# GLA mixer tail: last V/R projections split over two slots, transpose-bank switch moved later, and the output projection's weights loaded into `H_hi` in three column pieces

A Trainium2 kernel in raw Bass, reviewed for correctness before it was run.

## The reference

~~~python
import jax, jax.numpy as jnp
from jax import lax
import numpy as np
import math
D_MODEL = 1024
BATCH = 1
SEQ = 2048
DEPTH = 2
N_META = 16
N_MIXERS = 2
N_CONV_LAYERS = (DEPTH + 1) // 2
N_GLA_LAYERS = DEPTH // 2
DN_ALPHA = (2 * DEPTH) ** 0.25
DN_BETA = (8 * DEPTH) ** -0.25
LN_EPS = 1e-5
RMS_EPS = 1e-6
CONV_CH = D_MODEL
CONV_TAPS = 31
CONV_IN = 3 * CONV_CH
GLA_HEADS = 4
GLA_DK = D_MODEL // 2
GLA_DV = D_MODEL
GLA_HK = GLA_DK // GLA_HEADS
GLA_HV = GLA_DV // GLA_HEADS
GLA_GATE_RANK = 16
GLA_TAU = 16.0
GLA_CHUNK = 64
GLA_IN = 2 * GLA_DK + 2 * GLA_DV + GLA_GATE_RANK
def layer_norm(x, g, b):
    xf = x.astype(jnp.float32)
    mu = jnp.mean(xf, axis=-1, keepdims=True)
    xc = xf - mu
    var = jnp.mean(xc * xc, axis=-1, keepdims=True)
    y = xc * lax.rsqrt(var + LN_EPS) * g.astype(jnp.float32) + b.astype(jnp.float32)
    return y.astype(x.dtype)
def conformer_mixer(h, w_in, b_in, w_dw, b_dw, norm_g, norm_b, w_out, b_out):
    u = h @ w_in + b_in
    a, ga, z = jnp.split(u, 3, axis=-1)
    glu = a * jax.nn.sigmoid(ga)
    c = lax.conv_general_dilated(
        glu, w_dw[:, None, :].astype(glu.dtype), window_strides=(1,),
        padding=[(CONV_TAPS - 1, 0)], dimension_numbers=('NWC', 'WIO', 'NWC'),
        feature_group_count=CONV_CH) + b_dw
    c = jax.nn.silu(layer_norm(c, norm_g, norm_b))
    return (c * jax.nn.silu(z)) @ w_out + b_out
def _gla_chunk_step(S, inp):
    qc, kc, vc, gc = inp
    bc = jnp.cumsum(gc, axis=1)
    o_inter = jnp.einsum('bthd,bhde->bthe', qc * jnp.exp(bc), S)
    causal = jnp.tril(jnp.ones((GLA_CHUNK, GLA_CHUNK), dtype=bool))
    diff = bc[:, :, None] - bc[:, None, :]
    decay = jnp.exp(jnp.where(causal[None, :, :, None, None], diff, -jnp.inf))
    att = jnp.einsum('bthd,bshd,btshd->bhts', qc, kc, decay)
    o_intra = jnp.einsum('bhts,bshe->bthe', att, vc)
    b_last = bc[:, -1]
    S_new = jnp.exp(b_last)[..., None] * S + jnp.einsum(
        'bshd,bshe->bhde', kc * jnp.exp(b_last[:, None] - bc), vc)
    return S_new, o_inter + o_intra
def gla_mixer(h, w_in, w_a2, b_a, norm_g, w_out):
    B, L, _ = h.shape
    u = h @ w_in
    q, k, v, r, a1 = jnp.split(
        u, [GLA_DK, 2 * GLA_DK, 2 * GLA_DK + GLA_DV, 2 * GLA_DK + 2 * GLA_DV], axis=-1)
    glog = jax.nn.log_sigmoid((a1 @ w_a2 + b_a).astype(jnp.float32)) / GLA_TAU
    pad = GLA_CHUNK - N_META
    n_chunks = (L + pad) // GLA_CHUNK
    def prep(t, hd):
        t = jnp.pad(t.astype(jnp.float32), ((0, 0), (pad, 0), (0, 0)))
        return t.reshape(B, n_chunks, GLA_CHUNK, GLA_HEADS, hd).transpose(1, 0, 2, 3, 4)
    qs = prep(q, GLA_HK) * (GLA_HK ** -0.5)
    ks = prep(k, GLA_HK)
    vs = prep(v, GLA_HV)
    gs = prep(glog, GLA_HK)
    S0 = jnp.zeros((B, GLA_HEADS, GLA_HK, GLA_HV), jnp.float32)
    _, o = lax.scan(_gla_chunk_step, S0, (qs, ks, vs, gs))
    o = o.transpose(1, 0, 2, 3, 4).reshape(B, n_chunks * GLA_CHUNK, GLA_HEADS, GLA_HV)[:, pad:]
    o = o * lax.rsqrt(jnp.mean(o * o, axis=-1, keepdims=True) + RMS_EPS) * norm_g.astype(jnp.float32)
    o = o.reshape(B, L, GLA_DV).astype(h.dtype)
    return (o * jax.nn.silu(r)) @ w_out
def first_inputs(seed: int = 0) -> dict:
    key = jax.random.key(seed)
    ks = jax.random.split(key, 20)
    nrm = jax.random.normal
    f32 = jnp.float32
    Lc, Lg = N_CONV_LAYERS, N_GLA_LAYERS
    return {
        "x": nrm(ks[0], (BATCH, SEQ, D_MODEL), f32),
        "meta": nrm(ks[1], (N_META, D_MODEL), f32),
        "conv_w_in": nrm(ks[2], (Lc, D_MODEL, CONV_IN), f32) * D_MODEL ** -0.5,
        "conv_b_in": nrm(ks[3], (Lc, CONV_IN), f32) * 0.02,
        "conv_w_dw": nrm(ks[4], (Lc, CONV_TAPS, CONV_CH), f32) * CONV_TAPS ** -0.5,
        "conv_b_dw": nrm(ks[5], (Lc, CONV_CH), f32) * 0.02,
        "conv_norm_g": 1.0 + 0.02 * nrm(ks[6], (Lc, CONV_CH), f32),
        "conv_norm_b": nrm(ks[7], (Lc, CONV_CH), f32) * 0.02,
        "conv_w_out": nrm(ks[8], (Lc, CONV_CH, D_MODEL), f32) * (CONV_CH ** -0.5 * DN_BETA),
        "conv_b_out": nrm(ks[9], (Lc, D_MODEL), f32) * 0.02,
        "gla_w_in": nrm(ks[10], (Lg, D_MODEL, GLA_IN), f32) * D_MODEL ** -0.5,
        "gla_w_a2": nrm(ks[11], (Lg, GLA_GATE_RANK, GLA_DK), f32) * GLA_GATE_RANK ** -0.5,
        "gla_b_a": nrm(ks[12], (Lg, GLA_DK), f32) * 0.02,
        "gla_norm_g": 1.0 + 0.02 * nrm(ks[13], (Lg, GLA_HV), f32),
        "gla_w_out": nrm(ks[14], (Lg, GLA_DV, D_MODEL), f32) * (GLA_DV ** -0.5 * DN_BETA),
        "post_ln_g": 1.0 + 0.02 * nrm(ks[15], (DEPTH, D_MODEL), f32),
        "post_ln_b": nrm(ks[16], (DEPTH, D_MODEL), f32) * 0.02,
    }
def first_block(x, meta, conv_w_in, conv_b_in, conv_w_dw, conv_b_dw, conv_norm_g, conv_norm_b,
              conv_w_out, conv_b_out, gla_w_in, gla_w_a2, gla_b_a, gla_norm_g, gla_w_out,
              post_ln_g, post_ln_b):
    B = x.shape[0]
    h = jnp.concatenate(
        [jnp.broadcast_to(meta[None].astype(x.dtype), (B, N_META, D_MODEL)), x], axis=1)
    for i in range(DEPTH):
        j = i // N_MIXERS
        if i % N_MIXERS == 0:
            y = conformer_mixer(h, conv_w_in[j], conv_b_in[j], conv_w_dw[j], conv_b_dw[j],
                                conv_norm_g[j], conv_norm_b[j], conv_w_out[j], conv_b_out[j])
        else:
            y = gla_mixer(h, gla_w_in[j], gla_w_a2[j], gla_b_a[j], gla_norm_g[j], gla_w_out[j])
        h = layer_norm(DN_ALPHA * h + y, post_ln_g[i], post_ln_b[i])
    return h[:, N_META:]
DEPTH_2 = 1
D_MIX = D_MODEL
D_ATTN = D_MIX // 2
D_POOL = D_MIX - D_ATTN
HEAD_DIM = 64
N_Q_HEADS = D_ATTN // HEAD_DIM
N_KV_HEADS = 2
Q_PER_KV = N_Q_HEADS // N_KV_HEADS
D_KV = N_KV_HEADS * HEAD_DIM
WINDOW = 128
BLOCK = 128
N_BUCKETS = 32
MAX_DISTANCE = 128
POOL_WINDOWS = (2, 4, 8, 16)
N_POOL_GROUPS = len(POOL_WINDOWS)
POOL_GROUP = D_POOL // N_POOL_GROUPS
D_IN = 2 * D_ATTN + 2 * D_KV + 2 * D_POOL
EPS = 1e-6
NEG = -1e30
def rmsnorm(x, g):
    xf = x.astype(jnp.float32)
    y = xf * lax.rsqrt(jnp.mean(xf * xf, axis=-1, keepdims=True) + EPS)
    return (y * g.astype(jnp.float32)).astype(x.dtype)
def t5_bucket(rel):
    nb = N_BUCKETS // 2
    max_exact = nb // 2
    ret = jnp.where(rel > 0, nb, 0)
    n = jnp.abs(rel)
    nf = jnp.maximum(n, 1).astype(jnp.float32)
    large = max_exact + (jnp.log(nf / max_exact) / math.log(MAX_DISTANCE / max_exact)
                         * (nb - max_exact)).astype(jnp.int32)
    large = jnp.minimum(large, nb - 1)
    return ret + jnp.where(n < max_exact, n, large)
def banded_attention(q, k, v, rel_bias, sink):
    B, S = q.shape[0], q.shape[1]
    nb = S // BLOCK
    qb = q.reshape(B, nb, BLOCK, N_KV_HEADS, Q_PER_KV, HEAD_DIM)
    pad = ((0, 0), (BLOCK, BLOCK), (0, 0), (0, 0))
    kp = jnp.pad(k, pad).reshape(B, nb + 2, BLOCK, N_KV_HEADS, HEAD_DIM)
    vp = jnp.pad(v, pad).reshape(B, nb + 2, BLOCK, N_KV_HEADS, HEAD_DIM)
    kw = jnp.concatenate([kp[:, :-2], kp[:, 1:-1], kp[:, 2:]], axis=2)
    vw = jnp.concatenate([vp[:, :-2], vp[:, 1:-1], vp[:, 2:]], axis=2)
    scale = HEAD_DIM ** -0.5
    s = jnp.einsum('bnqkgd,bnskd->bnkgqs', qb, kw).astype(jnp.float32) * scale
    qi = jnp.arange(BLOCK)[:, None]
    kj = jnp.arange(3 * BLOCK)[None, :]
    rel = (kj - BLOCK) - qi
    bias = rel_bias.astype(jnp.float32)[t5_bucket(rel)]
    bias = jnp.transpose(bias, (2, 0, 1)).reshape(N_KV_HEADS, Q_PER_KV, BLOCK, 3 * BLOCK)
    key_pos = jnp.arange(nb)[:, None] * BLOCK - BLOCK + jnp.arange(3 * BLOCK)[None, :]
    valid = (jnp.abs(rel) <= WINDOW)[None] & ((key_pos >= 0) & (key_pos < S))[:, None, :]
    s = jnp.where(valid[None, :, None, None], s + bias[None, None], NEG)
    sk = sink.astype(jnp.float32).reshape(1, 1, N_KV_HEADS, Q_PER_KV, 1, 1)
    m = jnp.maximum(jnp.max(s, axis=-1, keepdims=True), sk)
    p = jnp.exp(s - m)
    p = p / (jnp.sum(p, axis=-1, keepdims=True) + jnp.exp(sk - m))
    o = jnp.einsum('bnkgqs,bnskd->bnqkgd', p.astype(v.dtype), vw)
    return o.reshape(B, S, N_Q_HEADS * HEAD_DIM)
def multiscale_pool(u, pool_w, pool_scale):
    B, S, _ = u.shape
    uf = u.astype(jnp.float32)
    c = jnp.concatenate([jnp.zeros((B, 1, D_POOL), jnp.float32), jnp.cumsum(uf, axis=1)], axis=1)
    t = jnp.arange(S)
    outs = []
    for gi, w in enumerate(POOL_WINDOWS):
        left = w // 2
        right = w - 1 - left
        lo = jnp.maximum(t - left, 0)
        hi = jnp.minimum(t + right + 1, S)
        sl = slice(gi * POOL_GROUP, (gi + 1) * POOL_GROUP)
        cg = c[..., sl]
        mean = (cg[:, hi] - cg[:, lo]) / (hi - lo).astype(jnp.float32)[None, :, None]
        outs.append(mean - uf[..., sl])
    y = jnp.stack(outs, axis=2)
    y = jnp.einsum('bsgc,gcd->bsgd', y, pool_w.astype(jnp.float32)).reshape(B, S, D_POOL)
    return (y * pool_scale.astype(jnp.float32)).astype(u.dtype)
def second_inputs(seed: int = 0) -> dict:
    key = jax.random.key(seed)
    ks = jax.random.split(key, 10)
    f32 = jnp.float32
    x = jax.random.normal(ks[0], (BATCH, SEQ, D_MODEL), f32)
    pre_norm_g = 1.0 + 0.05 * jax.random.normal(ks[1], (DEPTH_2, D_MODEL), f32)
    w_in = jax.random.normal(ks[2], (DEPTH_2, D_MODEL, D_IN), f32) * D_MODEL ** -0.5
    rel_bias = 0.5 * jax.random.normal(ks[3], (N_BUCKETS, N_Q_HEADS), f32)
    attn_sink = 0.5 * jax.random.normal(ks[4], (DEPTH_2, N_Q_HEADS), f32)
    pool_w = jax.random.normal(ks[5], (DEPTH_2, N_POOL_GROUPS, POOL_GROUP, POOL_GROUP), f32) * POOL_GROUP ** -0.5
    pool_scale = 1.0 + 0.1 * jax.random.normal(ks[6], (DEPTH_2, D_POOL), f32)
    w_out = jax.random.normal(ks[7], (DEPTH_2, D_MIX, D_MODEL), f32) * D_MIX ** -0.5
    post_norm_g = 1.0 + 0.05 * jax.random.normal(ks[8], (DEPTH_2, D_MODEL), f32)
    return {"x": x, "pre_norm_g": pre_norm_g, "w_in": w_in, "rel_bias": rel_bias,
            "attn_sink": attn_sink, "pool_w": pool_w, "pool_scale": pool_scale,
            "w_out": w_out, "post_norm_g": post_norm_g}
def second_block(x, pre_norm_g, w_in, rel_bias, attn_sink, pool_w, pool_scale, w_out, post_norm_g):
    B, S, _ = x.shape
    splits = [D_ATTN, D_ATTN + D_KV, D_ATTN + 2 * D_KV,
              2 * D_ATTN + 2 * D_KV, 2 * D_ATTN + 2 * D_KV + D_POOL]
    for l in range(DEPTH_2):
        h = rmsnorm(x, pre_norm_g[l])
        proj = jnp.einsum('bsd,de->bse', h, w_in[l])
        q, k, v, g_a, u_p, g_p = jnp.split(proj, splits, axis=-1)
        q = q.reshape(B, S, N_Q_HEADS, HEAD_DIM)
        k = k.reshape(B, S, N_KV_HEADS, HEAD_DIM)
        v = v.reshape(B, S, N_KV_HEADS, HEAD_DIM)
        a = banded_attention(q, k, v, rel_bias, attn_sink[l]) * jax.nn.silu(g_a)
        p = multiscale_pool(u_p, pool_w[l], pool_scale[l]) * jax.nn.silu(g_p)
        mixed = jnp.einsum('bse,ed->bsd', jnp.concatenate([a, p], axis=-1), w_out[l])
        x = x + rmsnorm(mixed, post_norm_g[l])
    return x
def setup_inputs(seed=0):
    out = dict(first_inputs(seed))
    for name, value in second_inputs(seed + 1).items():
        if name != "x":
            out[name + "_2"] = value
    return out
def reference(
    x, meta, conv_w_in, conv_b_in, conv_w_dw, conv_b_dw, conv_norm_g, conv_norm_b, conv_w_out,
    conv_b_out, gla_w_in, gla_w_a2, gla_b_a, gla_norm_g, gla_w_out, post_ln_g, post_ln_b,
    pre_norm_g_2, w_in_2, rel_bias_2, attn_sink_2, pool_w_2, pool_scale_2, w_out_2,
    post_norm_g_2,
):
    x = first_block(
        x, meta, conv_w_in, conv_b_in, conv_w_dw, conv_b_dw, conv_norm_g, conv_norm_b,
        conv_w_out, conv_b_out, gla_w_in, gla_w_a2, gla_b_a, gla_norm_g, gla_w_out, post_ln_g,
        post_ln_b,
    )
    return second_block(
        x, pre_norm_g_2, w_in_2, rel_bias_2, attn_sink_2, pool_w_2, pool_scale_2, w_out_2,
        post_norm_g_2,
    )
_drawn_inputs = setup_inputs
def setup_inputs(seed=0):
    import zlib
    import numpy as np
    out = dict(_drawn_inputs(seed))
    spreads = {}
    factors = {'conv_b_in': 8.0,
     'conv_b_dw': 8.0,
     'conv_norm_g': 8.0,
     'conv_norm_b': 8.0,
     'conv_b_out': 2.975,
     'gla_b_a': 8.0,
     'gla_norm_g': 8.0,
     'attn_sink_2': 8.0}
    for name, (base, spread) in spreads.items():
        noise = np.random.default_rng([zlib.crc32(name.encode()), seed]).standard_normal(out[name].shape)
        drawn = base * np.exp(spread * noise) if base else spread * noise
        out[name] = __import__('jax').numpy.asarray(drawn.astype(out[name].dtype))
    for name, factor in factors.items():
        out[name] = (out[name] * factor).astype(out[name].dtype)
    return out
~~~

## The kernel before

This version passed the check below.

Parts that the change does not touch are left out, as marked.

~~~python
from contextlib import ExitStack
import numpy as np
import concourse.bass as bass
from concourse import mybir
F32 = mybir.dt.float32
F16 = mybir.dt.float16
ACT = mybir.ActivationFunctionType
ALU = mybir.AluOpType
P = 128
D = 1024
KT = D // P
SEQ = 2048
META = 16
L = META + SEQ
DEPTH = 2
ALPHA = (2 * DEPTH) ** 0.25
LN_EPS = 1e-5
RMS_EPS = 1e-6
TAPS = 31
HALO = TAPS - 1
WS = 256.0
TW = [416, 416, 416, 408, 408]
TO = [sum(TW[:t]) for t in range(len(TW))]
NTT = len(TW)
PRM_TAP, PRM_BDW, PRM_BA, PRM_BG, PRM_BZ, PRM_NG, PRM_NB = 0, 31, 32, 33, 34, 35, 36
NPRM = 37
class Mem:
# ... lines 28 to 34 left out
    def sb(self, name, shape, dt=F32):
        return self.ctx.enter_context(self.nc.sbuf_tensor(f"{self.stage}_{name}", shape, dt))
    def ps(self, name, shape, dt=F32):
        return self.ctx.enter_context(self.nc.psum_tensor(f"{self.stage}_{name}", shape, dt))
    def sem(self, name):
        self.sems.append(self.nc.alloc_semaphore(name=f"{self.stage}_{name}"))
        return self.sems[-1]
class Ahead:
    def __init__(self, nc):
        self.nc, self.sem, self.count = nc, nc.alloc_semaphore(name="loaded_ahead"), 0
        self.half = nc.alloc_semaphore(name="half_loaded_ahead")
    def load(self, sp, dst, src):
        sp.dma_start(dst, src).then_inc(self.sem, 16)
        self.count += 16
def w_out_room(H):
    return H[:, :, :].rearrange("p k n -> p (k n)").bitcast(F32)[:, 0:KT * D].rearrange("p (k n) -> p k n", k=KT)
def w_out_rows(w_out):
    return w_out.rearrange("(k p) n -> p k n", p=P)
def kv_weights(early_w):
# ... lines 54 to 76 left out
NS = 1 + SEQ // P
LAST = NS - 1
GROUP = 4 * P
# ... lines 80 to 112 left out
def conv_layer(nc, ahead, out_w, next_loads, xT, conv_w, conv_prm, gate_z, rows_in, vecs, rows_out, C, H_hi, H_lo):
    g_dram, b_dram, bias_dram = vecs
    with ExitStack() as ctx:
        m = Mem(nc, ctx, "cv")
        G, A, Z = 0, 1, 2
        LAG = 2
        NW = KT * P
        HALF = SEQ // 2
        UNITS = 2 * KT
        XP = 4
        R, R0 = 3, 5
        CG = 4
        GROUPS = ((0, META + P), (META + P, 3 * P)) + tuple((META + g * GROUP, GROUP) for g in range(1, SEQ // GROUP))
        GROUP_OF = (0,) * 2 + (1,) * 3 + (2,) * 4 + (3,) * 4 + (4,) * 4
        EARLY = GROUPS[0][1]
        SUMS = {(1, 0): 2, (3, 1): 3, (7, 1): 4}
        TOTALS = {(1, 1): 2, (4, 0): 3, (8, 0): 4}
        SQUARES = {T: s - 1 for (s, h), T in SUMS.items() if T > 2}
        NORMS = {2: (2, range(2, 5)), 3: (2, range(5, KT)), 5: (3, range(2, 5)), 6: (3, range(5, KT)), 9: (4, range(2, 5)),
                 10: (4, range(5, KT))}
        UNITS_AT = {0: (1, range(2, KT)), 2: (2, range(2, 5)), 3: (2, range(5, KT))}
        UNITS_AT.update({4 * T - 8 + u: (T, range(2 * u, 2 * u + 2)) for T in (3, 4) for u in range(1, 4)})
        FIRST_UNITS = {s: (T, range(2)) for (s, h), T in TOTALS.items()}
# ... lines 136 to 328 left out
        with nc.Block() as block:
            @block.sync
            def _(sp):
# ... lines 332 to 342 left out
                def load_out_w(k):
                    if k < 2:
                        sp.wait_ge(s_wlp, 3 * KT - 3)
                    else:
                        sp.wait_ge(o_lo, k - 1)
                    sp.dma_start(ws[:, k % 2, :], w_out_rows(out_w)[:, k, :]).then_inc(o_w[k % 2], 16)
                def load_gate(T, k):
                    c0, w = GROUPS[T]
# ... lines 351 to 355 left out
                    sem, _ = gate_sem(T, k)
                    sp.dma_start(gate_at(T, k), gate_z[k][:, c0:c0 + w]).then_inc(sem, 16)
                def load_row(s):
                    if s >= 4:
# ... lines 360 to 444 left out
                for q in range(4):
                    sp.wait_ge(s_st[q], 16 * len(range(q, NS, 4)))
            @block.scalar
            def _(act):
                nc.scalar.preload_act_table_set("silu_and_others")
                def split_w(j, s):
# ... lines 451 to 453 left out
                    if old >= 0:
                        act.wait_ge(s_pj[s], (old + 1) * NTT)
                    if i >= 3:
                        nc.scalar.activation(ws[:, i % 2, :], ws[:, i % 2, :], ACT.Copy, scale=WS).then_inc(s_ws, 1)
# ... lines 458 to 594 left out
                for j in range(1, KT):
                    U = 2 * j
# ... lines 597 to 625 left out
                U = UNITS - 1
# ... lines 627 to 716 left out
            def _(pool):
# ... lines 718 to 768 left out
                for j in range(1, KT):
                    U = 2 * j
# ... lines 771 to 785 left out
                U = UNITS - 1
# ... lines 787 to 816 left out
            def _(pe):
# ... lines 818 to 841 left out
                def transposes(s):
                    n = n_of(s)
                    for h in range(2):
# ... lines 845 to 848 left out
                        if s == LAST:
                            pe.wait_ge(c_n, len(GROUPS) * KT)
                        elif s:
                            pe.wait_ge(s_th, 2 * s + h - 1)
# ... lines 853 to 894 left out
                for s in range(1, NS + 2):
                    if s < NS:
                        T = GROUP_OF[s]
# ... lines 898 to 916 left out
            def _(dve):
# ... lines 918 to 940 left out
                def taps(first, last):
                    for n in range(first, last):
                        U = max(V for V in range(UNITS) if taps_before(V) <= n)
# ... lines 944 to 1085 left out
def gla_out(nc, ahead, next_loads, rows_in, vecs, rows_out, pre_g, gs, early_w, front, M, H_hi, H_lo):
    g_dram, b_dram = vecs
    with ExitStack() as ctx:
        m = Mem(nc, ctx, "go")
        NR = SEQ // P
        END = NR - 1
# ... lines 1092 to 1100 left out
        FIRST = 2
# ... lines 1102 to 1133 left out
        with nc.Block() as block:
# ... lines 1135 to 1177 left out
            def _(act):
                nc.scalar.preload_act_table_set("sqrt_and_others")
                act.wait_ge(s_gs, 1)
                act.wait_ge(ahead.sem, loaded)
                for h in range(2):
                    for k in range(0 if h else FIRST, KT):
# ... lines 1184 to 1204 left out
                for s in range(NR + 2):
# ... lines 1206 to 1211 left out
                    if s == END - 1:
                        act.wait_ge(ahead.sem, next_loaded)
                        nc.scalar.activation(wkv[0][:, 0].rearrange("p k n -> p (k n)"), attn_slot(M, 0), ACT.Copy,
                                             scale=WS).then_inc(s_kh, 1)
# ... lines 1216 to 1253 left out
            def _(dve):
                for i, e in enumerate((LN_EPS / ALPHA ** 2, RMS_EPS)):
                    nc.vector.memset(eps[:, i:i + 1], e).then_inc(s_eps, 1)
                dve.wait_ge(ahead.sem, loaded)
                nc.vector.tensor_scalar(gs[:, :], gs[:, :], WS, None, ALU.mult).then_inc(s_gs, 1)
                dve.wait_ge(s_gs, 1)
# ... lines 1260 to 1318 left out
GH = 4
DK = D // 2 // GH
DV = D // GH
TAU = 16.0
BLK = 32
NB = P // BLK
NG = 1 + SEQ // GROUP
NCH = 1 + SEQ // P
NPIECE = 512
QK_PIECES, VR_PIECES = KT * 2 * DK // NPIECE, KT * 2 * DV // NPIECE
PIECES = QK_PIECES + VR_PIECES
VSLOTS = 5
# ... lines 1331 to 1335 left out
def chunks(G):
    return [(0, 0, META)] if G == 0 else [(4 * G - 3 + u, u * P, P) for u in range(4)]
def past(n):
    return None if isinstance(n, int) and n <= 0 else n
def gla_slot(M, i):
# ... lines 1341 to 1346 left out
def gla_mix(nc, ahead, next_w, next_gain, bias_in, w_heads, w_gate, M, H_hi, H_lo):
    with ExitStack() as ctx:
# ... lines 1349 to 1358 left out
        OM, OR, OL, OX = 0, 4 * NB, 8 * NB, 8 * NB + 4
        OI = [None, OX, OX + 8, OX + 20]
        NSM = OX + 36
# ... lines 1362 to 1368 left out
        S = m.sb("state", [P, DV])
# ... lines 1370 to 1377 left out
        zero, one, eps = cst[:, 0:1], cst[:, 1:2], cst[:, 2:3]
        loaded = ahead.count
        wa = [vr[:, s, :].bitcast(F16).rearrange("p (k n) -> p k n", k=KT) for s in (0, 1)]
        onehot, rel_bias, copies = bias_in
# ... lines 1382 to 1390 left out
        WIDE_PIECES = 8
        s_c = m.sem("constants")
        s_a1p, s_a1 = m.sem("a1_psum"), m.sem("a1_done")
        s_lg, s_q, s_k = m.sem("logit_psum"), m.sem("q_psum"), m.sem("k_psum")
        s_x, s_ab, s_e, s_ln = m.sem("logit"), m.sem("abs"), m.sem("exp_abs"), m.sem("log1p")
        s_g, s_bm = m.sem("log_sigmoid"), m.sem("decay_rel")
# ... lines 1397 to 1399 left out
        s_kv = m.sem("group_ready")
        s_vr, s_v, s_re, s_rl, s_rg, s_rs = (m.sem("vr_psum"), m.sem("v_done"), m.sem("r_exp"), m.sem("r_log"),
                                             m.sem("r_sigmoid"), m.sem("r_silu"))
        s_at, s_kt, s_am, s_kdn = m.sem("att_psum"), m.sem("kdT_psum"), m.sem("att_masked"), m.sem("kd_rows")
        s_vl, s_kdl, s_az = m.sem("v_lo_done"), m.sem("kd_rows_lo"), m.sem("att_psum_zero")
        s_att, s_ath, s_atl = m.sem("att_turned"), m.sem("att_hi_done"), m.sem("att_lo_done")
        s_o, s_ds, s_S = m.sem("o_psum"), m.sem("dS_psum"), m.sem("state_done")
        s_sq, s_l2, s_rst, s_og = m.sem("o_squares"), m.sem("o_log"), m.sem("o_rstd"), m.sem("gated")
        s_ot, s_hi, s_lo = m.sem("oT_psum"), m.sem("mixed_hi"), m.sem("mixed_lo")
        s_bl, s_bp, s_bs, s_bo = m.sem("bias_loaded"), m.sem("bias_psum"), m.sem("bias_rows"), m.sem("bias_copied")
        NCONST = 5
        AS = 16.0
        SD = lambda hd, G: hd * (2 + 6 * (NG - 1)) + 2 + 6 * G
        KV = lambda hd, G: hd * (1 + 5 * (NG - 1)) + 1 + 5 * G
        Q = lambda hd, G: hd * (NG - 1) + G
        ROW = lambda hd, c: hd * (NCH - 1) + c
        ROWS = lambda chunks: chunks - (chunks + NCH - 1) // NCH
        LEAD = NCH - 13
        CHUNKS = [(hd, G, c, off, n) for hd in range(GH) for G in range(NG) for c, off, n in chunks(G)]
        def v_half(h, cc, n):
            return vr[0:n, cc % VSLOTS, 0:DV].bitcast(F16)[:, h * DV:(h + 1) * DV]
        def before_it(hd, G):
            return (hd - 1, 0) if G == 0 else (hd, G - 2) if G >= 3 else (hd - 1, G + 2)
        def chunks_done(hd, G):
            return hd * NCH + 4 * G + 1
        def buf(x, i, G, w):
            return x[:, G % 2, 0:w] if G else first[:, i, 0:w]
        def decays(G):
            return sme[:, G % 2 if G else 2, :]
        def projections_before(R):
            hd, c = R[0], R[2]
            if c in (1, 5, 9):
                return [(hd, (c + 3) // 4 + 1)]
            if c in (12, 13) and hd + 1 < GH:
                return [(hd + 1, c - 12)]
            return []
        def slots():
            for i in range(len(CHUNKS) + LEAD):
                R = CHUNKS[i - LEAD] if i >= LEAD else None
                V = CHUNKS[i] if i < len(CHUNKS) else None
                yield projections_before(R) if R else [(0, i)] if i < 2 else [], R, V
        def next_pieces(R):
            hd, c = R[0], R[2]
            if hd + 1 == GH:
                return ()
            return {9: range(0, 2), 10: range(2, QK_PIECES), 12: range(QK_PIECES, PIECES)}.get(c, ())
        LATE = (GH - 1) * NCH + NCH - 5
        def oT_bank(cc):
            return p_ot if cc < LATE else p_vr[cc % 2][:, 0:2 * P]
        def mixed(hd, c, n):
            T, u = (c - 1) // 4, (c - 1) % 4
            c0, w = group_cols(T) if c else (0, META)
            tiles = M.bitcast(F16).rearrange("p (k l) -> p k l", l=2 * L)
            rows = tiles[:, 2 * hd:2 * hd + 2, :]
            first_col = 2 * c0 + (u * P if c else 0)
            return rows[:, :, first_col:first_col + n], rows[:, :, first_col + w:first_col + w + n]
        def piece(q):
            w, i = (wqk, q) if q < QK_PIECES else (wvr, q - QK_PIECES)
            return [x[:, :, :].rearrange("p k n -> p (k n)")[:, i * NPIECE:(i + 1) * NPIECE] for x in w]
        def room(hd, a, b):
            if a >= WIDE_PIECES and hd == GH - 1:
                c0 = group_cols(SEQ // GROUP - 1)[0]
                return M[:, (2 * hd - 2 + a - WIDE_PIECES) * L + c0:(2 * hd - 2 + a - WIDE_PIECES) * L + c0 + NPIECE]
            tile = (5 if hd < GH - 1 else 6) + a // 4
            return M[:, tile * L + a % 4 * NPIECE:tile * L + (a % 4 + b - a) * NPIECE]
        def staged(hd, q):
            if hd == 0:
                return gla_slot(M, 2 + q)
            return room(hd, q, q + 1) if hd < GH - 1 or q < WIDE_PIECES + 2 else wst[:, q % 2, :]
        with nc.Block() as block:
            @block.sync
            def _(sp):
                sp.dma_start(oh, onehot).then_inc(s_bl, 16)
                sp.dma_start(rb, rel_bias).then_inc(s_bl, 16)
                sp.dma_start(wg[:, :], w_gate[0]).then_inc(s_wg, 16)
                sp.wait_ge(s_bs, 1)
                rows = bass.AP(copies.tensor, copies.offset, [[(P + 1) * PITCH, HEADS], [PITCH, P + 1], [1, PITCH]])
                sp.dma_start(rows, spread_rows(vec, P + 1)).then_inc(s_bo, 16)
                for hd in range(1, GH):
                    sp.wait_ge(s_wl, 2 + PIECES * hd)
                    for a in range(0, PIECES if hd < GH - 1 else WIDE_PIECES, 4):
                        sp.dma_start(room(hd, a, a + 4), w_heads[hd, :, a * NPIECE:(a + 4) * NPIECE]).then_inc(s_ww[a // 4], 16)
                    if hd == GH - 1:
                        for q in range(WIDE_PIECES, PIECES):
                            sp.dma_start(staged(hd, q), w_heads[hd, :, q * NPIECE:(q + 1) * NPIECE]).then_inc(s_wp[q - WIDE_PIECES], 16)
                    sp.wait_ge(s_lg, hd * NG)
                    sp.wait_ge(s_x, hd * NG)
                    sp.dma_start(wg[:, :], w_gate[hd]).then_inc(s_wg, 16)
                ahead.load(sp, *next_gain)
                sp.wait_ge(s_k, GH * NG)
                sp.wait_ge(s_vr, GH * NCH)
                ahead.load(sp, w_out_room(H_hi), w_out_rows(next_w))
            @block.gpsimd
            def _(pool):
                nc.gpsimd.memset(ident[:, :], 0.0).then_inc(s_c, 1)
                nc.gpsimd.memset(mask[:, :], 1.0).then_inc(s_c, 1)
                for i, v in enumerate((0.0, 1.0, RMS_EPS)):
                    nc.gpsimd.memset(cst[:, i:i + 1], v).then_inc(s_c, 1)
                pool.wait_ge(s_c, NCONST)
                nc.gpsimd.affine_select(out=ident[:, :], in_=ident[:, :], compare_op=ALU.not_equal, fill=1.0, base=0,
                                        pattern=[[-1, P]], channel_multiplier=1).then_inc(s_c, 1)
                nc.gpsimd.affine_select(out=mask[:, :], in_=mask[:, :], compare_op=ALU.is_ge, fill=0.0, base=0,
                                        pattern=[[-1, P]], channel_multiplier=1).then_inc(s_c, 1)
                def group(hd, G):
                    g = hd * NG + G
                    w, nb = (META, 1) if G == 0 else (GROUP, 4 * NB)
                    bl = w // nb
                    blocks = lambda x: x.rearrange("p (i n) -> p i n", n=bl)
                    free = past(chunks_done(*before_it(hd, G)))
                    e = decays(G)
                    pool.wait_ge(s_se, g + 1)
                    if G:
                        pool.wait_ge(s_q1, Q(hd, G))
                        if free is not None:
                            pool.wait_ge(s_o, ROWS(free))
                        nc.gpsimd.tensor_tensor(blocks(buf(qi, 2, G, w)), blocks(buf(q1, 0, G, w)), spread(e[:, OM:OM + nb], bl),
                                                ALU.mult).then_inc(s_kv, 1)
                    pool.wait_ge(s_k1, g + 1)
                    if free is not None:
                        pool.wait_ge(s_kt, free)
                    nc.gpsimd.tensor_tensor(blocks(buf(kd, 3, G, w)), blocks(buf(k1, 1, G, w)), spread(e[:, OR:OR + nb], bl),
                                            ALU.mult).then_inc(s_kv, 1)
                    if G:
                        b = G % 2
                        if free is not None:
                            pool.wait_ge(s_at, NB * ROWS(free))
                        for I in (1, 2, 3):
# ... lines 1527 to 1536 left out
            def _(act):
                nc.scalar.preload_act_table_set("natural_log_exp_and_others")
                act.wait_ge(ahead.sem, loaded)
                def split(hd, qs):
                    for q in qs:
                        if not (isinstance(hd, int) and hd == 0):
                            if hd < GH - 1 or q < WIDE_PIECES:
                                act.wait_ge(s_ww[q // 4], 16 * hd)
                            else:
                                act.wait_ge(s_wp[q - WIDE_PIECES], 16)
                        if (v := past(hd * NG)) is not None:
                            act.wait_ge(s_k, v)
                        if q >= QK_PIECES and (v := past(hd * NCH)) is not None:
                            act.wait_ge(s_vr, v)
                        nc.scalar.activation(piece(q)[0], staged(hd, q), ACT.Copy, scale=WS).then_inc(s_wh, 1)
                split(0, range(PIECES))
# ... lines 1553 to 1589 left out
                def evac(hd, c, n):
                    cc = hd * NCH + c
                    pv, s = p_vr[cc % 2], vr[0:n, cc % VSLOTS, :]
                    rs = s[:, DV:2 * DV]
                    act.wait_ge(s_vr, cc + 1)
                    if cc == 4:
                        act.wait_ge(s_bo, 16)
# ... lines 1597 to 1607 left out
                def store_hi(hd, c, n):
                    act.wait_ge(s_ot, ROW(hd, c))
                    if hd == GH - 2 and c == 13:
                        act.wait_ge(s_wl, 2 + (GH - 1) * PIECES + WIDE_PIECES + 2)
                    hi = mixed(hd, c, n)[0]
                    nc.scalar.activation(hi, oT_bank(hd * NCH + c).rearrange("p (j n) -> p j n", j=2)[:, :, 0:n], ACT.Copy).then_inc(s_hi, 1)
                def squares(hd, G, c, off, n):
                    row = ROW(hd, c)
                    act.wait_ge(s_o, row)
# ... lines 1617 to 1624 left out
                for i, (before, R, V) in enumerate(slots()):
                    for group in before:
                        gate(*group)
                    if R and i > LEAD:
                        hd, G, c, off, n = CHUNKS[i - LEAD - 1]
                        if c:
                            store_hi(hd, c, n)
                    if V:
                        evac(V[0], V[2], V[4])
                    if R:
                        if R[2]:
                            squares(*R)
                        split(R[0] + 1, next_pieces(R))
                store_hi(GH - 1, NCH - 1, P)
            @block.tensor
            def _(pe):
                def tokens(G, off=0, n=None):
                    c0 = 0 if G == 0 else META + (G - 1) * GROUP + off
                    n = (META if G == 0 else GROUP) if n is None else n
                    return slice(c0, c0 + n), n
                for G in range(NG):
                    tk, n = tokens(G)
                    bank = p_lg if G == 0 else (p_k, p_q)[G % 2]
# ... lines 1648 to 1658 left out
                def project(hd, G):
                    g, (tk, n) = hd * NG + G, tokens(G)
                    pe.wait_ge(s_wg, 16 * (hd + 1))
                    if G == 0:
                        pe.wait_ge(s_a1, NG)
                    if (v := past(g)) is not None:
                        pe.wait_ge(s_x, v)
                    if G == 0:
                        nc.tensor.matmul(p_lg[:, 0:n], wg[0:32, 0:P], a1m[:, :], start=True, stop=True).then_inc(s_lg, 1)
                    else:
                        nc.tensor.matmul(p_lg[:, 0:n], wg[:, (G - 1) * P:G * P], a1[:, :], start=True,
                                         stop=True).then_inc(s_lg, 1)
                    pe.wait_ge(s_wl, 2 + hd * PIECES + QK_PIECES)
                    both = (p_q, slice(0, DK), s_q1, s_q, past(Q(hd, G - 1))), (p_k, slice(DK, 2 * DK), s_k1, s_k, past(g))
                    for bank, cols, free, done, v in both if G else both[1:]:
                        if v is not None:
                            pe.wait_ge(free, v)
                        for k in range(KT):
                            mm = three_pass(nc, bank[:, 0:n], wqk[0][:, k, cols], wqk[1][:, k, cols], H_hi[:, k, tk],
                                            H_lo[:, k, tk], k == 0, k == KT - 1)
                        mm.then_inc(done, 1)
                def project_vr(hd, G, c, off, n, between):
                    tk, _ = tokens(G, off, n)
                    if c == 0:
                        pe.wait_ge(s_wl, 2 + (hd + 1) * PIECES)
                    cc = hd * NCH + c
                    if (v := past(cc - 1)) is not None:
                        pe.wait_ge(s_vl, v)
                        if ROWS(v):
                            pe.wait_ge(s_rs, ROWS(v))
                    cols = slice(0, 2 * DV if c else DV)
                    for k in range(KT):
                        for work in between if k == KT // 2 else []:
                            work()
                        mm = three_pass(nc, p_vr[cc % 2][0:n, cols], H_hi[:, k, tk], H_lo[:, k, tk], wvr[0][:, k, cols],
                                        wvr[1][:, k, cols], k == 0, k == KT - 1)
                    mm.then_inc(s_vr, 1)
                def scores(hd, G, c, off, n):
                    cc, bl, w = hd * NCH + c, min(n, BLK), META if G == 0 else GROUP
                    pe.wait_ge(s_kv, KV(hd, G))
                    if cc:
                        pe.wait_ge(s_kdl, cc)
                    if c == 1 and hd == 0:
                        pe.wait_ge(s_az, 1)
                    if (v := ROW(hd, max(c - 1, 0))):
                        pe.wait_ge(s_am, v)
                    for I in range(n // bl if c else 0):
                        keys = kv[I][:, G % 2, (c - 1) % 4, :] if I else buf(k1, 1, G, w)[:, off:off + bl]
                        nc.tensor.matmul(p_at[I * bl:(I + 1) * bl, 0:(I + 1) * bl],
                                         buf(q1, 0, G, w)[:, off + I * bl:off + (I + 1) * bl], keys, start=True,
                                         stop=True).then_inc(s_at, 1)
                    nc.tensor.transpose(p_kd[0:n, :], buf(kd, 3, G, w)[:, off:off + n], ident[:, :]).then_inc(s_kt, 1)
                def transpose_att(hd, c):
                    pe.wait_ge(s_am, ROW(hd, c))
                    if (v := past(ROW(hd, c) - 1)) is not None:
                        pe.wait_ge(s_og, v)
                        pe.wait_ge(s_sq, v)
                    nc.tensor.transpose(p_att, att32[:, :], ident[:, :]).then_inc(s_att, 1)
                def transpose_o(hd, c, n):
                    cc = hd * NCH + c
                    pe.wait_ge(s_og, ROW(hd, c))
                    pe.wait_ge(s_S, cc + 1)
                    if cc == LATE:
                        pe.wait_ge(s_vl, GH * NCH)
                        pe.wait_ge(s_rs, GH * (NCH - 1))
                    if cc >= LATE + 2:
                        pe.wait_ge(s_lo, ROW(hd, c) - 2)
                    for j in range(2):
                        mm = nc.tensor.transpose(oT_bank(cc)[:, j * P:j * P + n], og[0:n, j * P:(j + 1) * P], ident[0:n, 0:n])
                    mm.then_inc(s_ot, 1)
                def outputs(hd, G, c, off, n):
                    cc, w = hd * NCH + c, META if G == 0 else GROUP
                    v_ = [v_half(h, cc, n) for h in range(2)]
                    pe.wait_ge(s_vl, cc + 1)
                    if c:
                        pe.wait_ge(s_S, cc)
                        if (v := past(ROW(hd, c) - 1)) is not None:
                            pe.wait_ge(s_og, v)
                            pe.wait_ge(s_sq, v)
                        pe.wait_ge(s_atl, ROW(hd, c))
                        nc.tensor.matmul(p_o[0:n, 0:DV], buf(qi, 2, G, w)[:, off:off + n], S[:, :], start=True, stop=False)
                        three_pass(nc, p_o[:, 0:DV], att[0][0:n, :], att[1][0:n, :], *v_, False, True).then_inc(s_o, 1)
                    pe.wait_ge(s_kdl, cc + 1)
                    if (v := past(cc)) is not None:
                        pe.wait_ge(s_S, v)
                        if cc <= LATE and ROWS(v):
                            pe.wait_ge(s_lo, ROWS(v))
                            pe.wait_ge(s_hi, ROWS(v))
                    three_pass(nc, p_s[:, 0:DV], kdn[0][0:n, :], kdn[1][0:n, :], *v_, True, True).then_inc(s_ds, 1)
                for i, (before, R, V) in enumerate(slots()):
                    for group in before:
                        project(*group)
                    old = None
                    if R:
                        scores(*R)
                        if i > LEAD:
                            hd, G, c, off, n = CHUNKS[i - LEAD - 1]
                            if c:
                                old = lambda: transpose_o(hd, c, n)
                    turn = [lambda: transpose_att(R[0], R[2])] if R and R[2] else []
                    if old and V:
                        turn.append(old)
                    if V:
                        hd2, G2, c2, off2, n2 = V
                        project_vr(hd2, G2, c2, off2, n2, turn)
                    else:
                        for work in turn:
                            work()
                    if R:
                        outputs(*R)
                    if old and not V:
                        old()
                transpose_o(GH - 1, NCH - 1, P)
            @block.vector
            def _(dve):
                dve.wait_ge(ahead.sem, loaded)
                for h in range(2):
                    nc.vector.tensor_scalar(wa[0][:, 4 * h:4 * h + 4, :].rearrange("p k n -> p (k n)"), gla_slot(M, h), WS, None,
                                            ALU.mult).then_inc(s_ah, 1)
                    dve.wait_ge(s_ah, h + 1)
                    nc.vector.scalar_tensor_tensor(out=wa[1][:, 4 * h:4 * h + 4, :].rearrange("p k n -> p (k n)"),
                                                   in0=gla_slot(M, h), scalar=WS,
                                                   in1=wa[0][:, 4 * h:4 * h + 4, :].rearrange("p k n -> p (k n)"),
                                                   op0=ALU.mult, op1=ALU.subtract).then_inc(s_wl, 1)
                def split(hd, qs):
                    for q in qs:
                        hi, lo = piece(q)
                        dve.wait_ge(s_wh, hd * PIECES + q + 1)
                        nc.vector.scalar_tensor_tensor(out=lo, in0=staged(hd, q), scalar=WS, in1=hi, op0=ALU.mult,
# ... lines 1788 to 1791 left out
                def gate(hd, G):
                    g = hd * NG + G
                    w, nb = (META, 1) if G == 0 else (GROUP, 4 * NB)
                    bl = w // nb
# ... lines 1796 to 1801 left out
                    if g:
                        dve.wait_ge(s_sd, SD(hd, G - 1) if G else SD(hd - 1, NG - 1))
                    for c, off, n in chunks(G):
                        nc.vector.tensor_tensor_scan(bc[:, off:off + n], xg[:, off:off + n],
                                                     bass.AP(zero.tensor, zero.offset, [list(zero.ap[0]), [0, n]]), 0.0, ALU.add,
                                                     ALU.add).then_inc(s_sc, 1)
                    bb = blocks(bc[:, 0:w])
                    mid = bb[:, :, bl // 2 - 1:bl // 2]
                    dve.wait_ge(s_sc, hd * NCH + chunks(G)[-1][0] + 1)
                    nc.vector.tensor_tensor(blocks(x), bb, spread(mid.rearrange("p i a -> p (i a)"), bl),
                                            ALU.subtract).then_inc(s_bm, 1)
                    if (v := past(g)) is not None:
                        dve.wait_ge(s_se, v)
                    view = lambda o, n: smd[:, o:o + n]
                    if G:
                        nc.vector.tensor_copy(view(OM, nb), mid.rearrange("p i a -> p (i a)")).then_inc(s_sd, 1)
                    nch, bpc = len(chunks(G)), nb // len(chunks(G))
                    last = bc[:, 0:w].rearrange("p (c n) -> p c n", c=nch)[:, :, w // nch - 1:w // nch].rearrange(
                        "p c a -> p (c a)")
# ... lines 1821 to 1829 left out
                    both = ((p_q, buf(q1, 0, G, w), l, (s_q, s_eq), Q(hd, G), AS * DK ** -0.5 / WS, s_q1),
                            (p_k, buf(k1, 1, G, w), x, (s_k, s_ek), g + 1, 1.0 / WS, s_k1))
                    for psum, out, e, ready, count, scale, done in both if G else both[1:]:
                        dve.wait_ge(ready[0], count)
# ... lines 1834 to 1840 left out
                def store_lo(hd, c, n):
                    dve.wait_ge(s_hi, ROW(hd, c))
                    hi, lo = mixed(hd, c, n)
                    nc.vector.tensor_tensor(lo, oT_bank(hd * NCH + c).rearrange("p (j n) -> p j n", j=2)[:, :, 0:n], hi,
                                            ALU.subtract).then_inc(s_lo, 1)
                def rows(hd, G, c, off, n):
                    cc, bl = hd * NCH + c, min(n, BLK)
                    if c:
# ... lines 1849 to 1871 left out
                def gate_r(hd, c, n):
# ... lines 1873 to 1875 left out
                    nc.vector.scalar_tensor_tensor(out=rs, in0=p_vr[cc % 2][0:n, DV:2 * DV], scalar=1.0 / (WS * AS), in1=rs,
                                                   op0=ALU.mult, op1=ALU.mult).then_inc(s_rs, 1)
                def state(hd, G, c, off, n):
                    cc = hd * NCH + c
                    dve.wait_ge(s_ds, cc + 1)
# ... lines 1881 to 1911 left out
HD = 64
QT = D // 2 // P
BAND = 3 * P
NBLK = SEQ // P
HEADS = 2 * QT
PITCH = 4 * P
WCOLS = KT * 2 * P
# ... lines 1919 to 1938 left out
def attn_mix(nc, ahead, next_w, w_tiles, sink, copies, early_w, front, M, H_hi, H_lo):
    with ExitStack() as ctx:
        m = Mem(nc, ctx, "at")
        NU = QT * NBLK
# ... lines 1943 to 1978 left out
        NCONST = 3
        CUT = 2
# ... lines 1981 to 1993 left out
        with nc.Block() as block:
            @block.sync
            def _(sp):
# ... lines 1997 to 2001 left out
                sp.wait_ge(s_vp, NBLK // 4)
                def load(p):
                    for h in range(2):
                        sp.wait_ge(s_wl, 2 * p + h)
# ... lines 2006 to 2031 left out
            def _(act):
                nc.scalar.preload_act_table_set("natural_log_exp_and_others")
                def split(i, h, buf):
                    if i < 2:
                        act.wait_ge(ahead.sem, loaded)
                    else:
                        act.wait_ge(s_w[h], 16 * i - 16)
# ... lines 2039 to 2082 left out
                for U in range(NU + 4):
# ... lines 2084 to 2086 left out
                    if U < NU:
# ... lines 2088 to 2099 left out
                        if U in (NU - 12, NU - 10):
                            h = (U - (NU - 12)) // 2
                            act.wait_ge(ahead.sem, next_loaded)
                            act.wait_ge(s_wl, 2 * QT + 1)
                            nc.scalar.activation(pool_piece(wu[0], h), attn_slot(M, 4 + h), ACT.Copy, scale=WS).then_inc(s_uh, 1)
# ... lines 2105 to 2315 left out
WINDOWS = (2, 4, 8, 16)
MARGIN = 8
# ... lines 2318 to 2324 left out
def pool_final(nc, ahead, w_pool_in, pool_w, pool_scale, edges, w_out, post_g, rows_in, rows_out, early_w, front, M, H_hi, H_lo):
    G = len(WINDOWS)
    NE = sum(w - 1 for w in WINDOWS)
    NT = SEQ // GROUP
    WIDE = SEQ + 2 * MARGIN
    with ExitStack() as ctx:
# ... lines 2331 to 2343 left out
        NR = SEQ // P
# ... lines 2345 to 2347 left out
        EPSS = RMS_EPS * WS * WS
# ... lines 2349 to 2359 left out
        SUMS = [sum(range(1, g + 1)) + g + 1 for g in range(G)]
# ... lines 2361 to 2367 left out
        def out_w_in(k):
            H, T = (H_hi, H_lo)[k % 4 // 2], k // 4
# ... lines 2370 to 2390 left out
        with nc.Block() as block:
            @block.sync
            def _(sp):
# ... lines 2394 to 2401 left out
                for k in range(KT):
                    if k % 4 == 0:
                        sp.wait_ge(s_g, NT * (G - 1) + k // 4 + 1)
                    sp.dma_start(out_w_in(k), in_four(w_out_rows(w_out)[:, k, :])).then_inc(o_w[k // 2], 16)
                sp.wait_ge(s_d, G)
                for i in range(2):
# ... lines 2408 to 2666 left out
def program(nc, xT, x_rows, conv_w, conv_prm, conv_w_out, conv_b_out, ln_g, ln_b, gla_w, gla_w_a, gla_w_gate,
            gla_gain, gla_w_out, pre_g, w_kv, w_attn, onehot, rel_bias, sink, w_pool, pool_w, pool_scale, edges, w_out,
            post_g, out):
    gate_z = nc.dram_tensor("gate_z", (KT, P, L), F32, kind="Internal").ap()
    h1 = nc.dram_tensor("h1_rows", (L, D), F32, kind="Internal").ap()
    h2 = nc.dram_tensor("h2_rows", (L, D), F32, kind="Internal").ap()
    copies = nc.dram_tensor("bias_copies", (HEADS, (P + 1) * PITCH), F32, kind="Internal").ap()
    with ExitStack() as ctx:
        H_hi = ctx.enter_context(nc.sbuf_tensor("H_hi", [P, KT, L], F16))
        H_lo = ctx.enter_context(nc.sbuf_tensor("H_lo", [P, KT, L], F16))
        M = ctx.enter_context(nc.sbuf_tensor("mixed", [P, KT * L], F32))
        gain = ctx.enter_context(nc.sbuf_tensor("row_gain", [P, 2], F32))
# ... lines 2679 to 2682 left out
        early_w = ctx.enter_context(nc.sbuf_tensor("early_w", [P, 2, WCOLS // 2], F32))
        front = ctx.enter_context(nc.psum_tensor("front", [P, 2, 512], F32))
# ... lines 2685 to 2735 left out
def kernel(**inputs):
# ... lines 2737 to 2740 left out
    args = {name: nc.dram_tensor(name, a.shape, F32, kind="ExternalInput").ap() for name, a in arrays.items()}
    out = nc.dram_tensor("out", (SEQ, D), F32, kind="ExternalOutput").ap()
# ... lines 2743 to 2746 left out
~~~

## The change

The end of the GLA mixer is rebalanced. The last three V/R projections are each spread over two slots, so that the tensor engine has work to place between the dependent steps of the final chunks, and the output transposes stay in `p_ot` until the last two chunks. The output projection's weights are also fetched sooner: the load into the `H_hi` space is cut into three column ranges, and each range starts once the token groups it replaces have been projected for the last head.

~~~diff
--- before.py
+++ after.py
@@ -1417,8 +1417,12 @@
         LEAD = NCH - 13
         CHUNKS = [(hd, G, c, off, n) for hd in range(GH) for G in range(NG) for c, off, n in chunks(G)]
         def v_half(h, cc, n):
             return vr[0:n, cc % VSLOTS, 0:DV].bitcast(F16)[:, h * DV:(h + 1) * DV]
+        LAST_V = len(CHUNKS) - 3
+        HALVED = {i: LAST_V + (i - LAST_V) // 2 if (i - LAST_V) % 2 else None for i in range(LAST_V, LAST_V + 6)}
+        def begun(i):
+            return CHUNKS[HALVED[i + 1]] if i in HALVED and HALVED[i] is None else None
         def before_it(hd, G):
             return (hd - 1, 0) if G == 0 else (hd, G - 2) if G >= 3 else (hd - 1, G + 2)
         def chunks_done(hd, G):
             return hd * NCH + 4 * G + 1
@@ -1435,16 +1439,17 @@
             return []
         def slots():
             for i in range(len(CHUNKS) + LEAD):
                 R = CHUNKS[i - LEAD] if i >= LEAD else None
-                V = CHUNKS[i] if i < len(CHUNKS) else None
+                late = HALVED.get(i, i)
+                V = CHUNKS[late] if late is not None and late < len(CHUNKS) else None
                 yield projections_before(R) if R else [(0, i)] if i < 2 else [], R, V
         def next_pieces(R):
             hd, c = R[0], R[2]
             if hd + 1 == GH:
                 return ()
             return {9: range(0, 2), 10: range(2, QK_PIECES), 12: range(QK_PIECES, PIECES)}.get(c, ())
-        LATE = (GH - 1) * NCH + NCH - 5
+        LATE = GH * NCH - 2
         def oT_bank(cc):
             return p_ot if cc < LATE else p_vr[cc % 2][:, 0:2 * P]
         def mixed(hd, c, n):
             T, u = (c - 1) // 4, (c - 1) % 4
@@ -1485,11 +1490,12 @@
                     sp.wait_ge(s_lg, hd * NG)
                     sp.wait_ge(s_x, hd * NG)
                     sp.dma_start(wg[:, :], w_gate[hd]).then_inc(s_wg, 16)
                 ahead.load(sp, *next_gain)
-                sp.wait_ge(s_k, GH * NG)
-                sp.wait_ge(s_vr, GH * NCH)
-                ahead.load(sp, w_out_room(H_hi), w_out_rows(next_w))
+                for c0, c1, G, c in ((0, D // 2, 2, 8), (D // 2, 3 * D // 4, 3, 12), (3 * D // 4, D, NG - 1, NCH - 1)):
+                    sp.wait_ge(s_k, (GH - 1) * NG + G + 1)
+                    sp.wait_ge(s_vr, (GH - 1) * NCH + c + 1)
+                    ahead.load(sp, w_out_room(H_hi)[:, :, c0:c1], w_out_rows(next_w)[:, :, c0:c1])
             @block.gpsimd
             def _(pool):
                 nc.gpsimd.memset(ident[:, :], 0.0).then_inc(s_c, 1)
                 nc.gpsimd.memset(mask[:, :], 1.0).then_inc(s_c, 1)
@@ -1676,24 +1682,25 @@
                         for k in range(KT):
                             mm = three_pass(nc, bank[:, 0:n], wqk[0][:, k, cols], wqk[1][:, k, cols], H_hi[:, k, tk],
                                             H_lo[:, k, tk], k == 0, k == KT - 1)
                         mm.then_inc(done, 1)
-                def project_vr(hd, G, c, off, n, between):
+                def project_vr(hd, G, c, off, n, ks, between):
                     tk, _ = tokens(G, off, n)
                     if c == 0:
                         pe.wait_ge(s_wl, 2 + (hd + 1) * PIECES)
                     cc = hd * NCH + c
-                    if (v := past(cc - 1)) is not None:
+                    if ks[0] == 0 and (v := past(cc - 1)) is not None:
                         pe.wait_ge(s_vl, v)
                         if ROWS(v):
                             pe.wait_ge(s_rs, ROWS(v))
                     cols = slice(0, 2 * DV if c else DV)
-                    for k in range(KT):
-                        for work in between if k == KT // 2 else []:
+                    for k in ks:
+                        for work in between if k == ks[len(ks) // 2] else []:
                             work()
                         mm = three_pass(nc, p_vr[cc % 2][0:n, cols], H_hi[:, k, tk], H_lo[:, k, tk], wvr[0][:, k, cols],
                                         wvr[1][:, k, cols], k == 0, k == KT - 1)
-                    mm.then_inc(s_vr, 1)
+                    if ks[-1] == KT - 1:
+                        mm.then_inc(s_vr, 1)
                 def scores(hd, G, c, off, n):
                     cc, bl, w = hd * NCH + c, min(n, BLK), META if G == 0 else GROUP
                     pe.wait_ge(s_kv, KV(hd, G))
                     if cc:
@@ -1755,19 +1762,19 @@
                             hd, G, c, off, n = CHUNKS[i - LEAD - 1]
                             if c:
                                 old = lambda: transpose_o(hd, c, n)
                     turn = [lambda: transpose_att(R[0], R[2])] if R and R[2] else []
-                    if old and V:
+                    work_on, ks = (V, range(KT // 2, KT)) if V and i in HALVED else (V, range(KT)) if V else (begun(i), range(KT // 2))
+                    if old and work_on:
                         turn.append(old)
-                    if V:
-                        hd2, G2, c2, off2, n2 = V
-                        project_vr(hd2, G2, c2, off2, n2, turn)
+                    if work_on:
+                        project_vr(*work_on, ks, turn)
                     else:
                         for work in turn:
                             work()
                     if R:
                         outputs(*R)
-                    if old and not V:
+                    if old and not work_on:
                         old()
                 transpose_o(GH - 1, NCH - 1, P)
             @block.vector
             def _(dve):
~~~

## The check

The check is the build for the chip, then a run in the instruction-level simulator with its race detector on. The run must end, and the outputs must be finite and agree with the reference within bounds. The ways it can end:

A. it passes
B. a data race: two accesses to the same memory (SBUF, PSUM or DRAM) that nothing orders, a PSUM bank conflict among them
C. a semaphore race: a wait that different increments can meet, or an increment or clear that is not ordered with a wait and can change what the wait sees
D. deadlock or hang: instructions wait on each other for ever, whether the build finds the cycle, the simulator stops, or the run times out
E. NaN or inf turns up in an output or on the way
F. wrong values: finite, but they differ from the reference by more than the check allows
G. a read of memory that was never written or still holds another tile's data, or an access out of bounds
H. the build refuses the kernel: no space, an operand or instruction that the hardware rules do not allow, or a check of the builder such as low-precision accumulation
I. the chip stops the program with an error

## The review, before the run

**Slot schedule.** With `NCH` = 17 there are 68 chunks, `LEAD` = 4 and `LAST_V` = 65. `HALVED` is {65: None, 66: 65, 67: None, 68: 66, 69: None, 70: 67}. The tensor engine begins chunks 65, 66 and 67 in slots 65, 67 and 69 and ends them in slots 66, 68 and 70. `outputs` of chunk 67 runs in slot 71, so each V is ready before its use. `s_vr` is incremented only when `ks[-1] == KT - 1`, so the total stays 68.

**Open accumulation in `p_vr`.** `start` is set only at k = 0 and `stop` only at k = 7. Scores, outputs and transposes between the halves go to other tiles. The free-bank wait runs when `ks[0] == 0`, before the first write. For chunk 67 it asks for `s_vl` >= 66, which chunk 65 supplies in slot 66. Safe.

**`LATE` = 66.** Only chunks 66 and 67 are transposed into `p_vr[0]` and `p_vr[1]`. This happens from slot 71, after `s_vl` >= 68 and `s_rs` >= 64. `outputs(66)` waits for `s_lo` >= 62, which is the row of chunk 65, transposed earlier in the same slot through `turn`. `outputs(67)` skips that wait, and its `old` comes afterwards. No cycle shows on the tensor or scalar engine. The vector engine's slot loop is not shown; if it delays `store_lo` past `state` whenever V is None, slot 65 could hang.

**`ahead` counts.** Three loads add 48 to `ahead.count`. `gla_out` waits for the full `loaded` total, so partial counts do not matter.

**The three loads into `H_hi`.** This place deserves the least trust. `w_out_room` flattens `H_hi`, bitcasts it to fp32, keeps `0:KT * D` and splits it into rows of 1024 fp32, which is 2048 fp16. `H_hi` itself is `[P, KT, L]` with L = 2064. The two pitches differ by 16 fp16, so weight row k starts 16k columns before tile k, inside the tail of tile k-1.

The first piece, `0:D // 2`, therefore writes flat fp16 `2048k .. 2048k + 1024`:
- k = 1 covers columns 2048..2063 of tile 0.
- k = 7 starts at 14336; tile 6 starts at 12384, so it covers columns 1952..2063 of tile 6.

These are the last tokens of the sequence, not the first 1040. The upper edges of the pieces were matched to groups (1024 <= 1040 and 1536 <= 1552), but the lower edge wraps into the previous tile.

The waits for this piece are `s_k` >= 18 and `s_vr` >= 60, meaning group 2 and chunk 8 of the last head. `s_vr` reaches 60 in slot 59. Two readers come later:
- `project(3, 4)` reads `H_hi[:, k, 1552:2064]` in slot 64, before chunk c = 9 is consumed.
- `project_vr` of c = 16 reads columns 1936..2063 in slots 69 and 70.

Neither waits on `ahead.sem`, and the sync queue does not wait for either before this DMA. The DMA write and the matmul reads are unordered in both directions. The old code waited for `s_k` >= 20 and `s_vr` >= 68 before any byte was written.

The second piece stays inside tile k (for k = 7, columns 912..1423), and its waits cover it. The third waits for everything. Only the first piece is exposed.

If nothing flagged the race, the 2 MiB transfer would probably land before slot 64. Up to 112 final token columns in tiles 0..6 would then be fp32 weight bits read as fp16, giving wrong values or NaN. The race detector should report the unordered access first.

**Shapes.** The sliced destination and source are both `[P, KT, w]` fp32, and alignment is sound.

Chances: A 4%, B 83%, C 1%, D 5%, E 2%, F 4%, G 0.5%, H 0.4%, I 0.1%.

Forecast: B

## The result

The version failed with a data race.

~~~text
RaceCondition: Single-core race (core 0)
READ(H_hi) without proper synchronization with prior op WRITE(H_hi) that updates loaded_ahead to 256, but this READ only waited on loaded_ahead >= 224. The prior op is SDMA packets on HWDGE queue of SP (qSPDynamicHW) engines 0,1,2,3,4,5,6,7,8,9,10,11,12,13,14,15 (#204 on engine 0).
Prior Instruction I-8478 :  SP DMACopy wait:S[gm_vr_psum]>=60 out=[dt.float32@H_hi_set:[[8256, 128], [1024, 8], [1, 512]]] in=[dt.float32@gla_w_out_set:[[1024, 128], [131072, 8], [1, 512]]] queue=qSPDynamicHW mode=Copy oob_is_err=True cce_op=AluOpType.bypass single_packet=False ant_dge_precooked=True  update:S[loaded_ahead]+=16
Current Instruction I-15103 :  PE Matmult wait:S[gm_q_rel]>=15 out=[dt.float32@gm_q_set:[[512, 128], [1, 512]]] in=[dt.float16@H_hi_set+1552:[[16512, 128], [1, 512]], dt.float16@gm_wqk_hi_set:[[2048, 128], [1, 128]]] start_tensor_calc=True stop_tensor_calc=False tile_size=(128, 128) tile_position=(0, 0) 
~~~

## The repair

A later version passed the same check. Against the failing version:

~~~diff
--- before.py
+++ after.py
@@ -41,19 +41,19 @@
         return self.sems[-1]
 class Ahead:
     def __init__(self, nc):
         self.nc, self.sem, self.count = nc, nc.alloc_semaphore(name="loaded_ahead"), 0
         self.half = nc.alloc_semaphore(name="half_loaded_ahead")
     def load(self, sp, dst, src):
         sp.dma_start(dst, src).then_inc(self.sem, 16)
         self.count += 16
 def w_out_room(H):
-    return H[:, :, :].rearrange("p k n -> p (k n)").bitcast(F32)[:, 0:KT * D].rearrange("p (k n) -> p k n", k=KT)
+    return H[:, :, :].rearrange("p k n -> p (k n)").bitcast(F32).rearrange("p (k n) -> p k n", k=KT)[:, :, 0:D]
 def w_out_rows(w_out):
     return w_out.rearrange("(k p) n -> p k n", p=P)
 def kv_weights(early_w):
     return [early_w[:, h, :].bitcast(F16).rearrange("p (s k n) -> p s k n", s=2, k=KT) for h in range(2)]
 def token_tile(T):
     return slice(META + T * GROUP, META + (T + 1) * GROUP)
 def three_pass(nc, out, w_hi, w_lo, x_hi, x_lo, first, last):
     nc.tensor.matmul(out, w_hi, x_hi, start=first, stop=False)
     nc.tensor.matmul(out, w_hi, x_lo, start=False, stop=False)
~~~

## Why

**The fault.** Two lines disagree about where the rows of the weights lie. `w_out_room` keeps `[:, 0:KT * D]` of the flattened fp32 view and then splits it into `KT` rows, so weight row k starts at flat fp16 element 2048k. `H_hi` is `[P, KT, L]` with `L` = 2064, so token tile k starts at 2064k. The message prints both pitches: `[1024, 8]` fp32 for the DMA, and `[16512, 128]` = 8 × 2064 fp16 for the tensor.

The old code hid this. It waited for `s_k` >= `GH * NG` = 20 and `s_vr` >= `GH * NCH` = 68 before it wrote any byte. By then every projection had read `H_hi`, so the pitch did not matter.

The change cuts the load into column pieces. Each piece waits only for the groups whose token columns it is meant to replace. The first, `(0, D // 2, 2, 8)`, waits for `s_k` >= 3·5 + 2 + 1 = 18 and `s_vr` >= 3·17 + 8 + 1 = 60. That frees columns 0..1039 of each tile.

The piece writes flat fp16 2048k .. 2048k + 1023. For k >= 1 this begins 16k elements below tile k, in the tail of tile k-1. Row 1 covers columns 2048..2063 of tile 0. Row 7 covers columns 1952..2063 of tile 6.

**The message.** The writer is the first piece: `wait:S[gm_vr_psum]>=60` and a column count of 512. `loaded_ahead` goes to 256. That fits `loaded` = 224 at the mixer's start, plus 16 for `next_gain`, plus 16 for this load.

The reader is a matmul on `H_hi_set+1552`, 512 columns, into `gm_q`, with `start_tensor_calc=True`. It waits for `gm_q_rel>=15`, and `past(Q(hd, G - 1))` gives 3·4 + 3 = 15 for `hd` = 3, `G` = 4. So it is the k = 0 pass of `project(3, 4)`. The overlap is columns 2048..2063 of tile 0.

On the tensor engine `s_vr` reaches 60 in slot 59. `project(3, 4)` comes in slot 64, because `projections_before` asks for it at c = 9, chunk 60, plus `LEAD` = 4. Nothing makes the DMA wait for that read, and the tensor engine has no wait on this load.

The V/R projection of c = 16 reads columns 1936..2063 in slots 69 and 70 and is exposed in the same way. The checker stopped at the earlier reader.

**The repair.** Its single changed line splits the full view by `KT` first, giving 1032 fp32 per tile, and then takes `[:, :, 0:D]`. Weight row k now lies inside tile k, columns 0..2047. The three pieces write columns 0..1023, 1024..1535 and 1536..2047. The first two waits free columns up to 1039 and 1551, and the third waits for the last group and chunk.

This is a cure: bytes still to be read are no longer written. `HALVED`, `begun`, `LATE` and the three waits stay as they were, and that version passed, so they were not at fault.

The message could be taken as asking for a wait on `loaded_ahead` in the tensor engine. That would be the wrong order: the projection would then read weights in place of tokens in the overlapping columns for certain (not run). Going back to the old waits for all three pieces would also be correct but would give up the early start (not run).

**Not settled.** Only the first unordered pair is reported. No output values of the failing version are printed. How much of the DMA had landed when the matmul read is not printed.

## On a chip

Yes, it could do harm: the DMA may land before slot 64, and the last head's Q, K, V and R projections would then read fp32 weight bits as fp16 in up to 112 final token columns of tiles 0..6, with no error raised. This rests on the code's order and on the Trainium skill's "Trainium Architecture — The Big Picture", which says that engines run in parallel and are ordered only through semaphores; it was not run on a chip.

## The review in hindsight

The review was right in letter and cause. The deciding step was to work out the helper's row pitch against the tensor's own: "The two pitches differ by 16 fp16, so weight row k starts 16k columns before tile k, inside the tail of tile k-1." It checked the lower edges of the first two pieces as well as the upper ones, where the match "1024 <= 1040 and 1536 <= 1552" looks deliberate and complete.

It then named the reader that the tool reported, `project(3, 4)` at column 1552 in slot 64, and cleared the second piece with numbers and the third by its full wait.

One small flaw is that "would probably land before slot 64" is given without any timing arithmetic. The doubt about a hang in slot 65 rested on vector-engine lines that are left out; the repaired version keeps that schedule and passed.

## What to carry to other kernels

When one wait for everything is split into finer waits per region, check that the written view and the read view agree on where each region lies. Compare the row pitches, and check both edges of every piece for the first and the last row. A reused buffer whose view drops padding before it splits into rows can be harmless behind a full wait and wrong behind a partial one. When the checker says that a read did not wait for a write, first decide which of the two must come first, because adding the named wait can fix the wrong order in place.
